# A change to a kernel

A Trainium2 kernel in Tile. Each change is traced through the code before it is run; then its result is given, and at the end why.

## The inputs

From the reference program:

~~~python
D_MODEL = 2048
BATCH = 1
SEQ = 256
DEPTH = 2
CHUNK = 64
EPS = 1e-6
D_POOL = D_MODEL // 2
POOL_WINDOWS = (2, 4, 8, 16)
N_POOL_GROUPS = len(POOL_WINDOWS)
POOL_GROUP = D_POOL // N_POOL_GROUPS
D_CONV = D_MODEL // 2
CONV_K = 31
D_AB_IN = D_POOL + 2 * D_CONV
D_SHORT = D_MODEL
SHORT_K = 3
D_FF = 4 * D_MODEL
N_EVEN = (DEPTH + 1) // 2
N_ODD = DEPTH // 2
DEPTH_2 = 1
N_ATT_HEADS = 8
HEAD_DIM = 128
ATT_WIDTH = N_ATT_HEADS * HEAD_DIM
MOBA_BLOCK = 256
MOBA_TOPK = 3
Q_CHUNK = 128
N_SGU_GROUPS = 8
SGU_GROUP_DIM = 128
SGU_WIDTH = N_SGU_GROUPS * SGU_GROUP_DIM
SGU_CHUNK = 128
IN_SPLITS = (ATT_WIDTH, ATT_WIDTH, ATT_WIDTH, ATT_WIDTH,
             SGU_WIDTH, SGU_WIDTH, SGU_WIDTH,
             D_MODEL, D_MODEL)
IN_WIDTH = 4 * ATT_WIDTH + 3 * SGU_WIDTH + 2 * D_MODEL
NEG_INF = -1e30
_drawn_inputs = setup_inputs
def setup_inputs(seed=0):
    out = dict(first_inputs(seed))
    for name, value in second_inputs(seed + 1).items():
        if name != "x":
            out[name + "_2"] = value
    return out
def setup_inputs(seed=0):
    import zlib
    import numpy as np
    out = dict(_drawn_inputs(seed))
    spreads = {}
    factors = {'ffn_pre_g': 2.84,
     'ffn_post_g': 3.299,
     'conv_ln_g': 4.443,
     'conv_ln_b': 5.141,
     'norm_g_2': 8.0,
     'q_norm_g_2': 30.011,
     'k_norm_g_2': 30.722,
     'sgu_norm_g_2': 27.69,
     'b_spatial_2': 5.959}
    for name, (base, spread) in spreads.items():
        noise = np.random.default_rng([zlib.crc32(name.encode()), seed]).standard_normal(out[name].shape)
        drawn = base * np.exp(spread * noise) if base else spread * noise
        out[name] = __import__('jax').numpy.asarray(drawn.astype(out[name].dtype))
    for name, factor in factors.items():
        out[name] = (out[name] * factor).astype(out[name].dtype)
    return out
~~~

## The kernel

This version passes the check below. Parts that the changes do not touch are left out, as marked.

~~~python
from collections import deque
import numpy as np
import concourse.bacc as bacc
import concourse.bass as bass
import concourse.tile as tile
from concourse import mybir
from concourse.bass_utils import run_bass_kernel_spmd
F32 = mybir.dt.float32
F32R = mybir.dt.float32r
AF = mybir.ActivationFunctionType
ALU = mybir.AluOpType
AX = mybir.AxisListType
P = 128
S = 256
D = 2048
KT = D // P
HALF = 1024
EPS = 1e-6
TAPS = 31
NB = 6
NRAW = 4
NTMP = 10
WINDOWS = (2, 4, 8, 16)
NEG = -1e30
def stream():
    out = []
    def fm(arr, units, grouped=False):
        if grouped:
            out.extend(("g4", arr, tuple(units[:4]), i) for i in range(8))
            units = units[4:]
        for u in units:
            out.extend(("fm", arr, u, h) for h in range(2))
    def ffn(l):
        def f1(c):
            fm(f"w1_{l}", [c * 8 + i for i in range(8)], grouped=(c == 0))
        def f2(c):
            out.extend(("w2", f"w2_{l}", c, d) for d in range(16))
        f1(0)
        for c in range(1, 8):
            f1(c)
            f2(c - 1)
        f2(7)
    fm("ab_in", [8 + b * 8 + j for j in range(7) for b in range(2)], grouped=True)
    out.extend(("raw", "ab_u", blk, i) for blk in range(2) for i in range(8))
    fm("ab_in", [15, 23])
    out.extend(("pool", "pool", 0, h) for h in range(2))
    for h in range(2):
        out.extend(("fm", "ab_out", d, h) for d in range(16))
    ffn(0)
    fm("sc_in", [b * 16 + j for j in range(16) for b in (1, 2, 0)], grouped=True)
    fm("sc_out", list(range(16)), grouped=True)
    ffn(1)
# ... lines 53 to 62 left out
VEC = {}
def _vec(name, n):
    VEC[name] = (sum(v[1] for v in VEC.values()), n)
# ... lines 66 to 69 left out
NV = sum(v[1] for v in VEC.values())
class Body:
    def __init__(self, tc, aps):
# ... lines 73 to 78 left out
        self.hooks, self.bg = deque(), deque()
        self.hold = False
        self.rate = 1
    def dma(self, upto):
        live = [j for j in self.halves if j >= self.cur and self.seq[j][0] == "raw"]
        while self.loaded < min(upto, self.n, min(live + [self.n]) + NRAW):
            t = self.rawp.tile([P, HALF], F32, name="raw", tag="raw")
            self.nc.sync.dma_start(t, self.a["w"][self.loaded])
            self.raws[self.loaded] = t
            self.loaded += 1
    def prep(self, upto):
        while self.prepped < min(upto, self.n):
            j = self.prepped
            self.dma(j + 1)
            if j not in self.raws:
                break
            raw = self.raws.pop(j)
            self.prepped += 1
            if self.seq[j][0] == "raw":
                self.halves[j] = raw
                self.dma(self.prepped + NRAW)
                continue
            h = self.hp.tile([P, HALF], F32R, name="wh", tag="wh")
            l = self.hp.tile([P, HALF], F32R, name="wl", tag="wl")
            self.nc.scalar.activation(h, raw, AF.Copy)
            self.nc.vector.tensor_tensor(l, raw, h.bitcast(F32), ALU.subtract)
            self.halves[j] = (h, l)
            if self.cur:
                self.dma(self.prepped + NRAW)
    def flush(self):
        todo, self.pending = self.pending, []
        for f in todo:
            rest = f()
            if callable(rest):
                self.waiting.append(rest)
        if not self.hold:
            todo, self.waiting = self.waiting, []
            for f in todo:
                f()
    def run_late(self):
        todo, self.late = self.late, []
        for f in todo:
            f()
    def take(self, key, n=1):
        for i in range(n):
            assert self.seq[self.cur + i][0] == key[0] and self.seq[self.cur + i][1] == key[1], (
                key, self.seq[self.cur + i])
        if self.hooks:
            self.hooks.popleft()()
        self.flush()
        self.prep(self.cur + NB)
        self.run_late()
        budget = n * self.rate
        while self.bg and budget > 0:
            budget -= self.bg.popleft()() or 0
        got = [self.halves.pop(self.cur + i) for i in range(n)]
        self.cur += n
        return got
    def mm(self, ps, wt, i, xs, k, first, last, wide=True):
        h, l = wt[0][:, i * P:(i + 1) * P], wt[1][:, i * P:(i + 1) * P]
        te = self.nc.tensor
        if wide:
            te.matmul(ps[:, 0:512], h, xs[:, k, 0:512], start=first, stop=False)
            te.matmul(ps[:, 256:512], l, xs[:, k, 0:256], start=False, stop=last)
        else:
            te.matmul(ps[:, 0:256], h, xs[:, k, 0:256], start=first, stop=False)
            te.matmul(ps[:, 0:256], h, xs[:, k, 256:512], start=False, stop=False)
            te.matmul(ps[:, 0:256], l, xs[:, k, 0:256], start=False, stop=last)
    def bank(self, name="ps"):
        return self.psp.tile([P, 512], F32, name=name, tag="ps")
    def unit(self, key, xs, evac, wide=True, nh=2, k0=0):
        got = self.take(key, nh)
        ps = self.bank()
        n = nh * 8
        for k in range(n):
            self.mm(ps, got[k // 8], k % 8, xs, k0 + k, k == 0, k == n - 1, wide)
        self.pending.append(lambda: evac(ps))
    def group(self, key, fill, evacs, wide=True, first=False):
        xs = self.xs
        if first:
            for k in range(0, KT, 2):
                self.nc.sync.dma_start(self.x[:, k:k + 2], self.a["x"][:, k:k + 2])
                fill(k)
                fill(k + 1)
                if k < 12:
                    self.prep(k // 2 + 1)
        ps = [self.bank() for _ in range(4)]
        for i in range(8):
            h, l = self.take(("g4", key[1]))[0]
            for e in range(2):
                k = 2 * i + e
                if not first:
                    fill(k)
                for u in range(4):
                    o = (e * 4 + u) * P
                    self.mm(ps[u], (h[:, o:o + P], l[:, o:o + P]), 0, xs, k, k == 0, k == KT - 1, wide)
        for u in range(4):
            self.pending.append(lambda u=u: evacs[u](ps[u]))
    def as_group(self, key, evac, fill=None):
        xs = self.xs
        ps = [self.bank() for _ in range(2)]
        te = self.nc.tensor
        for i in range(8):
# ... lines 182 to 195 left out
        ps = [self.bank() for _ in range(2)]
# ... lines 197 to 204 left out
    def tmp(self, name="tmp", w=S):
        return self.tp.tile([P, w], F32, name=name, tag="tmp")
    def small(self, n, name="sm"):
        return self.sp.tile([P, n], F32, name=name, tag=f"sm{n}", bufs={1: 2, 2: 14, 8: 16, 16: 6}[n])
    def v(self, name, i, n=1):
        o = VEC[name][0]
        return self.vec[:, o + i:o + i + n]
    def add_halves(self, out, ps):
        t = self.tmp("half")
        self.nc.scalar.activation(t, ps[:, 0:256], AF.Copy)
        self.nc.vector.tensor_tensor(out, ps[:, 256:512], t, ALU.add)
    def split(self, hi, lo, src):
        self.nc.scalar.activation(hi, src, AF.Copy)
        self.late.append(lambda: self.nc.vector.tensor_tensor(lo, src, hi.bitcast(F32), ALU.subtract))
    def stat(self, acc, src, k):
        if k == 0:
            self.nc.scalar.activation(acc, src, AF.Square)
        else:
            q = self.tmp("sq")
            self.nc.scalar.activation(q, src, AF.Square)
            self.nc.vector.tensor_tensor(acc, acc, q, ALU.add)
    def token_sums(self, tiles):
        ps = self.bank("ssq")
        n = len(tiles)
        for i, t in enumerate(tiles):
            for b in range(2):
                self.nc.tensor.matmul(ps[:, b:b + 1], t[:, b * P:(b + 1) * P], self.cst["ones"][:, 0:1],
                                      start=i == 0 and b == 0, stop=i == n - 1 and b == 1)
        return ps[:, 0:2]
    def rsqrt(self, ssq, n, w, name="rs", pool_tile=None):
        ve = self.nc.vector
        a, y, t = self.small(w), self.small(w), self.small(w)
        out = pool_tile if pool_tile is not None else self.small(w, name)
        ve.tensor_scalar(a, ssq, 1.0 / n, EPS, ALU.mult, ALU.add)
        self.nc.scalar.activation(t, a, AF.Sqrt)
        ve.reciprocal(y, t)
        u = self.small(w)
        ve.tensor_tensor(u, y, y, ALU.mult)
        w2 = self.small(w)
        ve.scalar_tensor_tensor(w2, u, -0.5, a, ALU.mult, ALU.mult)
        ve.scalar_tensor_tensor(out, w2, 1.5, y, ALU.add, ALU.mult)
        return out
    def bcast(self, col):
        dg = self.tmp("diag")
        for b in range(2):
            self.nc.vector.tensor_scalar(dg[:, b * P:(b + 1) * P], self.cst["ident"], col[:, b:b + 1], None, ALU.mult)
        ps = self.bank("bc")
        self.nc.tensor.matmul(ps[:, 0:256], self.cst["ones"], dg, start=True, stop=True)
        return ps[:, 0:256]
    def warm(self, func):
        d = self.small(1, "warm")
        self.nc.scalar.activation(d, self.cst["ones"][:, 0:1], func)
    def fill_plain(self, g):
        def fill(k):
            hi, lo = self.xs[:, k, 0:256], self.xs[:, k, 256:512]
            self.nc.scalar.activation(hi, self.x[:, k], AF.Copy, scale=g[:, k:k + 1])
            self.nc.vector.scalar_tensor_tensor(lo, self.x[:, k], g[:, k:k + 1], hi.bitcast(F32),
                                                ALU.mult, ALU.subtract)
        return fill
    def fill_post(self, rps, g):
        m, plain = self.m, self.fill_plain(g)
        def fill(k):
            t = self.tmp("upd")
            self.nc.vector.tensor_tensor(t, m[:, k], rps, ALU.mult)
            self.nc.vector.tensor_tensor(self.x[:, k], self.x[:, k], t, ALU.add)
            plain(k)
        return fill
    def prenorm_hooks(self, gap=1):
        acc = self.accp.tile([P, S], F32, name="acc", tag="acc")
        self.hold = True
        def h0():
            for k in range(KT):
                self.stat(acc, self.x[:, k], k)
        def h1():
            ssq = self.token_sums([acc])
            self.rsqrt(ssq, D, 2, pool_tile=self.rcol)
        def h2():
            ps = self.bcast(self.rcol)
            self.nc.scalar.activation(self.rbc, ps, AF.Copy)
            self.hold = False
        nop = [lambda: None] * gap
        self.hooks.extend([h0] + nop + [h1] + nop + [h2])
    def post_rms(self, tiles, fold=None):
        ssq = self.token_sums(tiles)
        ve = self.nc.vector
        if fold is None:
            return self.rsqrt(ssq, D, 2)
        f2 = self.small(2)
        ve.tensor_tensor(f2, fold, fold, ALU.mult)
        s2 = self.small(2)
        ve.tensor_tensor(s2, ssq, f2, ALU.mult)
        y = self.rsqrt(s2, D, 2)
        out = self.small(2)
        ve.tensor_tensor(out, y, fold, ALU.mult)
        return out
    def m_stat(self, d, g):
        m, gain = self.m, lambda: self.nc.scalar.activation(m[:, d], m[:, d], AF.Copy, scale=g[:, d:d + 1])
        if d == 0:
            self.acc = self.accp.tile([P, S], F32, name="acc", tag="acc")
            self.nc.scalar.activation(self.acc, m[:, d], AF.Square)
            gain()
            return
        q = self.tmp("sq")
        self.nc.scalar.activation(q, m[:, d], AF.Square)
        gain()
        if d == KT - 1:
            self.sq_last = q
            return
        self.late.append(lambda: self.nc.vector.tensor_tensor(self.acc, self.acc, q, ALU.add))
        if d == KT - 3:
            self.warm(AF.Sqrt)
    def end_phase(self, fold=None):
        self.flush()
        self.run_late()
        return self.bcast(self.post_rms([self.acc, self.sq_last], fold))
    def mixer0(self):
        nc, tc, xs, m = self.nc, self.tc, self.xs, self.m
        ve, sc, te = nc.vector, nc.scalar, nc.tensor
        with tc.tile_pool(name="l0", bufs=1) as p, tc.tile_pool(name="l0r", bufs=3) as pr:
            ut = p.tile([P, 2, 1024], F32, name="ut")
            win = p.tile([P, 4, 384], F32, name="win")
            nc.scalar.dma_start(win, self.a["win"])
            cv = p.tile([P, 8, S], F32, name="cv")
            xp = p.tile([P, 8, 512], F32R, name="xp")
            st = {}
            def ev_u(c):
                def f(ps):
                    for b in range(2):
                        sc.activation(ut[:, b, c * 512:(c + 1) * 512], ps[b], AF.Copy, scale=self.rcol[:, b:b + 1])
                return f
# ... lines 335 to 341 left out
            def ev_v(j):
                def f(ps):
                    t = pr.tile([P, TAPS - 1 + S], F32, name="vt", tag="vt", bufs=8)
                    st["v", j] = t
                    ve.memset(t[:, 0:TAPS - 1], 0.0)
                    ve.tensor_tensor(t[:, TAPS - 1:], ps[:, 0:256], self.rbc, ALU.mult)
                return f
            def ev_g(j):
                def f(ps):
                    t = st["v", j]
                    s, sg = self.tmp("gs"), self.tmp("sig")
                    ve.tensor_tensor(s, ps[:, 0:256], self.rbc, ALU.mult)
                    sc.activation(sg, s, AF.Sigmoid)
                    self.late.append(lambda: ve.tensor_tensor(t[:, TAPS - 1:], t[:, TAPS - 1:], sg, ALU.mult))
                    self.bg.append(lambda: tap0(j, t))
                    self.bg.extend([lambda k=k: tap(j, t, k) for k in range(1, TAPS)])
                    self.bg.append(lambda: total(j))
                    if j == 7:
                        self.bg.extend(norm)
                return f
            def tap0(j, t):
                ve.tensor_scalar(cv[:, j], t[:, 0:S], self.v("conv_w", j * TAPS), self.v("conv_b", j),
                                 ALU.mult, ALU.add)
                return 1
            def tap(j, t, k):
                ve.scalar_tensor_tensor(cv[:, j], t[:, k:k + S], self.v("conv_w", j * TAPS + k), cv[:, j],
                                        ALU.mult, ALU.add)
                return 1
            def total(j):
                if j == 0:
                    st["ln"] = self.lnp.tile([P, 512], F32, name="ln")
                te.matmul(st["ln"][:, 0:256], self.cst["ones"], cv[:, j], start=j == 0, stop=j == 7)
            def center(j):
                ve.scalar_tensor_tensor(cv[:, j], st["ln"][:, 0:256], -1.0 / 1024, cv[:, j], ALU.mult, ALU.add)
                q = st["q", j] = self.tmp("sq")
                sc.activation(q, cv[:, j], AF.Square)
                return 1
            def var(j):
                te.matmul(st["ln"][:, 256:512], self.cst["ones"], st["q", j], start=j == 0, stop=j == 7)
            def ln_rs():
                row = self.sp.tile([1, S], F32, name="row", tag="row")
                sc.activation(row, st["ln"][0:1, 256:512], AF.Copy)
                ps = self.bank("lnv")
                for b in range(2):
                    te.matmul(ps[:, b:b + 1], row[:, b * P:(b + 1) * P], self.cst["ones"][0:1, 0:1],
                              start=b == 0, stop=b == 1)
                st["rs"] = self.rsqrt(ps[:, 0:2], 1024, 2)
                return 4
            def ln_bc():
                st["rb"] = self.accp.tile([P, S], F32, name="lnr", tag="lnr")
                sc.activation(st["rb"], self.bcast(st["rs"]), AF.Copy)
                self.warm(AF.Silu)
                return 2
            def act(j):
                t, y = self.tmp("ln"), self.tmp("ys")
                ve.tensor_tensor(t, cv[:, j], st["rb"], ALU.mult)
                sc.activation(y, t, AF.Silu, bias=self.v("ln_b", j), scale=self.v("ln_g", j))
                self.split(xs[:, 8 + j, 0:256], xs[:, 8 + j, 256:512], y)
                return 2
            norm = [lambda: center(0)]
            for i in range(1, 8):
                norm += [lambda i=i: center(i), lambda i=i: var(i - 1)]
            norm += [lambda: var(7), ln_rs, ln_bc] + [lambda j=j: act(j) for j in range(8)]
            g = self.v("mix_pre", 0, 16)
            acc = self.accp.tile([P, S], F32, name="acc", tag="acc")
            plain = self.fill_plain(g)
            def fill(k):
                plain(k)
                self.stat(acc, self.x[:, k], k)
            key = ("fm", "ab_in")
            self.hold = True
            self.group(key, fill, [ev_v(0), ev_g(0), ev_v(1), ev_g(1)], wide=False, first=True)
            self.rsqrt(self.token_sums([acc]), D, 2, pool_tile=self.rcol)
            sc.activation(self.rbc, self.bcast(self.rcol), AF.Copy)
            self.hold = False
            self.rate = 3
            for j in range(2, 7):
                self.unit(key, xs, ev_v(j), wide=False)
                self.unit(key, xs, ev_g(j), wide=False)
            for k in range(KT):
                sc.activation(m[:, k], self.x[:, k], AF.Copy, scale=g[:, k:k + 1])
            self.rate = 10
            for c in range(2):
                self.raw_group(("raw", "ab_u"), m, ev_u(c))
            self.rate = 3
            self.unit(key, xs, ev_v(7), wide=False)
            self.unit(key, xs, ev_g(7), wide=False)
            for j in range(8):
                pool(j)
            got = self.take(("pool", "pool"), 2)
            def ev_pool(i, ps):
                t = self.tmp("mix")
# ... lines 434 to 447 left out
                def f(ps):
                    ve.tensor_tensor(m[:, d], m[:, d], ps[:, 0:256], ALU.add)
                    self.m_stat(d, self.v("mix_post", 0, 16))
# ... lines 451 to 463 left out
    def ffn(self, l, rps):
        nc, m = self.nc, self.m
        ve, sc = nc.vector, nc.scalar
        with self.tc.tile_pool(name=f"ffn{l}", bufs=2) as p:
            hid = {}
            def ev1(c, i):
                def f(ps):
                    if i == 0:
                        hid[c] = p.tile([P, 8, 512], F32R, name="hid", tag="hid")
                    s = p.tile([P, S], F32, name="s", tag="s", bufs=10)
                    self.add_halves(s, ps)
                    def rest():
                        a, q = self.tmp("relu"), self.tmp("a2")
                        ve.scalar_tensor_tensor(a, s, 0.0, self.rbc, ALU.max, ALU.mult)
                        sc.activation(q, a, AF.Square)
                        self.split(hid[c][:, i, 0:256], hid[c][:, i, 256:512], q)
                    return rest
                return f
            def f1(c, first=0):
                for i in range(first, 8):
                    self.unit(("fm", f"w1_{l}"), self.xs, ev1(c, i))
            def ev2(c, d):
                def f(ps):
                    if c == 0:
                        sc.activation(m[:, d], ps[:, 0:256], AF.Copy)
                    else:
                        ve.tensor_tensor(m[:, d], m[:, d], ps[:, 0:256], ALU.add)
                    ve.tensor_tensor(m[:, d], m[:, d], ps[:, 256:512], ALU.add)
                    if c == 7:
                        self.m_stat(d, self.v("ffn_post", 16 * l, 16))
                return f
            def f2(c):
                for d in range(16):
                    self.unit(("w2", f"w2_{l}"), hid[c], ev2(c, d), nh=1)
            fill = self.fill_post(rps, self.v("ffn_pre", 16 * l, 16))
            self.group(("fm", f"w1_{l}"), fill, [ev1(0, i) for i in range(4)])
            self.prenorm_hooks()
            f1(0, 4)
# ... lines 502 to 506 left out
    def mixer1(self, rps):
        nc, m, xs = self.nc, self.m, self.xs
        ve, sc = nc.vector, nc.scalar
        with self.tc.tile_pool(name="sc", bufs=4) as p:
            st = {}
            r2 = p.tile([P, S], F32, name="r2", bufs=1)
            def ev_c(j):
                def f(ps):
                    st["c", j] = p.tile([P, S], F32, name="c", tag="c")
                    self.add_halves(st["c", j], ps)
                return f
            def ev_u(j):
                def f(ps):
                    s = p.tile([P, S], F32, name="u", tag="u")
                    self.add_halves(s, ps)
                    ve.tensor_tensor(s, s, st["c", j], ALU.mult)
                    def rest():
                        if j == 0:
                            ve.tensor_tensor(r2, self.rbc, self.rbc, ALU.mult)
                        t = p.tile([P, 2 + S], F32, name="cu", tag="cu")
                        ve.memset(t[:, 0:2], 0.0)
                        ve.tensor_tensor(t[:, 2:], s, r2, ALU.mult)
                        o = st["o", j] = p.tile([P, S], F32, name="co", tag="co")
                        ve.tensor_scalar(o, t[:, 0:S], self.v("sc_w", 3 * j), None, ALU.mult)
                        for k in (1, 2):
                            ve.scalar_tensor_tensor(o, t[:, k:k + S], self.v("sc_w", 3 * j + k), o,
                                                    ALU.mult, ALU.add)
                    return rest
                return f
            def ev_b(j):
                def f(ps):
                    s = p.tile([P, S], F32, name="b", tag="b")
                    self.add_halves(s, ps)
                    return lambda: ve.tensor_tensor(m[:, j], s, st["o", j], ALU.mult)
# ... lines 541 to 545 left out
            self.prenorm_hooks()
            for e in evs[4:]:
                self.unit(key, xs, e)
            def ev_o(d):
                def f(ps):
                    self.add_halves(m[:, d], ps)
                    self.m_stat(d, self.v("mix_post", 16, 16))
                return f
            self.flush()
            self.run_late()
            key = ("fm", "sc_out")
            self.group(key, self.fill_split(m), [ev_o(d) for d in range(4)])
            for d in range(4, 16):
                self.unit(key, xs, ev_o(d))
            return self.end_phase(fold=self.rcol)
    def hybrid(self, rps):
        nc, tc, m, xs, cst = self.nc, self.tc, self.m, self.xs, self.cst
        ve, sc, te = nc.vector, nc.scalar, nc.tensor
        att, su = m[:, 0:8], m[:, 8:16]
        ss8 = lambda: self.small(8)
        scale = 128.0 ** -0.5
        st = {}
        pb = tc.tile_pool(name="b2", bufs=1)
        p0 = pb.__enter__()
        vb = p0.tile([P, 2, 1024], F32, name="vb")
        with tc.tile_pool(name="att", bufs=2) as p:
            qk = {w: p.tile([P, 8, S], F32, name=w, bufs=1) for w in "qk"}
            v = p.tile([P, 2, 1024], F32, name="v", bufs=1)
            def ev_qk(w, c):
                def f(ps):
                    t = [p.tile([P, 512], F32, name="tok", tag="tok", bufs=4) for _ in range(2)]
# ... lines 577 to 579 left out
                    for b in range(2):
                        q = p.tile([P, 512], F32, name="tsq", tag="tsq", bufs=1)
                        sc.activation(q, t[b], AF.Square)
                        ve.tensor_reduce(ss[:, 4 * b:4 * b + 4], q.rearrange("p (h d) -> p h d", h=4),
                                         AX.X, ALU.add)
                    def norm():
                        r8 = self.rcol[:, :, None].to_broadcast([P, 2, 4])
                        halves = lambda a: a.rearrange("p (b h) -> p b h", b=2)
# ... lines 588 to 607 left out
                def f(ps):
                    for b in range(2):
                        sc.activation(dst[:, b, c * 512:(c + 1) * 512], ps[b], AF.Copy,
                                      scale=self.rcol[:, b:b + 1])
                return f
            def scores(h):
# ... lines 614 to 616 left out
                t = p.tile([P, 384], F32, name="lg", tag="lg")
# ... lines 618 to 631 left out
            def turn_p(h):
# ... lines 633 to 635 left out
                t = st["pt", h] = p.tile([P, 384], F32, name="pt", tag="pt")
# ... lines 637 to 666 left out
        pxa = tc.tile_pool(name="xab", bufs=1)
        px = pxa.__enter__()
        xa = px.tile([P, 8, 512], F32R, name="xa")
        xb = px.tile([P, 8, 512], F32R, name="xb")
        with tc.tile_pool(name="sgu", bufs=1) as p:
            wt = p.tile([P, 8, P], F32, name="wt")
            bs = p.tile([P, 8, P], F32, name="bs")
# ... lines 674 to 677 left out
            ss = p.tile([P, 16], F32, name="ss")
# ... lines 679 to 681 left out
            def ssq_v(b, c):
                q = p.tile([P, 512], F32, name="q", tag="q")
# ... lines 684 to 692 left out
                ve.scalar_tensor_tensor(sl, sl, st["rs"][:, 8 * b + g:8 * b + g + 1], cst["gs"], ALU.mult, ALU.mult)
# ... lines 694 to 709 left out
            def ev_ub(j):
                def f(ps):
                    s = self.tmp("ub")
                    self.add_halves(s, ps)
                    ve.tensor_tensor(s, s, self.rbc, ALU.mult)
                    sc.activation(su[:, j], s, AF.Gelu_apprx_tanh)
                return f
            def ev_z(src, dst, j):
                def f(ps):
                    s, z = self.tmp("z"), self.tmp("sz")
                    self.add_halves(s, ps)
                    ve.tensor_tensor(s, s, self.rbc, ALU.mult)
                    sc.activation(z, s, AF.Silu)
                    def g():
                        ve.tensor_tensor(z, z, src[:, j], ALU.mult)
                        sc.activation(dst[:, j, 0:256], z, AF.Copy)
                        ve.tensor_tensor(dst[:, j, 256:512], z, dst[:, j, 0:256].bitcast(F32), ALU.subtract)
                    self.late.append(g)
# ... lines 728 to 741 left out
        with tc.tile_pool(name="gate", bufs=2) as p:
            def ev_gate(w):
                def f(ps):
                    s = self.tmp("g")
                    self.add_halves(s, ps)
                    ve.tensor_tensor(s, s, self.rbc, ALU.mult)
                    z = st["gate", w] = p.tile([P, S], F32, name="gate" + w, tag="gate" + w)
                    sc.activation(z, s, AF.Sigmoid)
                return f
            def ev_proj(w, d):
                def f(ps):
                    s = self.tmp("y")
                    self.add_halves(s, ps)
                    if w == "a":
                        ve.tensor_tensor(m[:, d], s, st["gate", w], ALU.mult)
                    else:
                        ve.tensor_tensor(s, s, st["gate", w], ALU.mult)
                        ve.tensor_tensor(m[:, d], m[:, d], s, ALU.add)
# ... lines 760 to 765 left out
            def ev_out(d):
                def f(ps):
                    t = p.tile([P, S], F32, name="res", tag="res", bufs=4)
                    ve.tensor_tensor(t, self.x[:, d], ps[:, 0:256], ALU.add)
                    ve.tensor_tensor(t, t, ps[:, 256:512], ALU.add)
                    nc.sync.dma_start(self.a["out"][:, d], t)
# ... lines 772 to 781 left out
    def drain(self):
        while self.bg:
            self.bg.popleft()()
        self.run_late()
    def fill_split(self, src):
        def fill(k):
            hi, lo = self.xs[:, k, 0:256], self.xs[:, k, 256:512]
            self.nc.scalar.activation(hi, src[:, k], AF.Copy)
            self.nc.vector.tensor_tensor(lo, src[:, k], hi.bitcast(F32), ALU.subtract)
        return fill
    def build(self):
        nc, tc, a = self.nc, self.tc, self.a
        with tc.tile_pool(name="base", bufs=1) as base, \
                tc.tile_pool(name="raw", bufs=NRAW) as self.rawp, \
                tc.tile_pool(name="wts", bufs=NB) as self.hp, \
                tc.tile_pool(name="tmp", bufs=NTMP) as self.tp, \
                tc.tile_pool(name="small", bufs=4) as self.sp, \
                tc.tile_pool(name="acc", bufs=2) as self.accp, \
                tc.tile_pool(name="ps", bufs=7, space=bass.MemoryType.PSUM) as self.psp, \
                tc.tile_pool(name="ln", bufs=1, space=bass.MemoryType.PSUM) as self.lnp:
            self.x = base.tile([P, KT, S], F32, name="x")
            self.m = base.tile([P, KT, S], F32, name="m")
            self.xs = base.tile([P, KT, 512], F32R, name="xs")
            self.vec = base.tile([P, NV], F32, name="vec")
            self.rbc = base.tile([P, S], F32, name="rbc")
            self.rcol = base.tile([P, 2], F32, name="rcol")
            cst = base.tile([P, NC], F32, name="cst")
            self.cst = {}
            o = 0
            for name, w in CST:
                self.cst[name] = cst[:, o:o + w]
                o += w
            nc.scalar.dma_start(self.vec, a["vec"])
            nc.scalar.dma_start(cst[:, 0:NSHAPE], a["cst"])
            for i, w in enumerate("qks"):
                nc.scalar.dma_start(self.cst["g" + w], a["rows"][i].partition_broadcast(P))
            rps = self.mixer0()
            rps = self.ffn(0, rps)
            rps = self.mixer1(rps)
            rps = self.ffn(1, rps)
            self.hybrid(rps)
CST = (("ident", P), ("ones", P), ("mask", 2 * P), ("gq", P), ("gk", P), ("gs", P))
NC = sum(w for _, w in CST)
NSHAPE = NC - 3 * P
# ... lines 826 to 838 left out
def columns(a):
    return np.asarray(a).reshape(-1, P).T
def weight_stream(i):
    def fm(w):
        kt, n = w.shape[0] // P, w.shape[1] // P
        return w.reshape(kt // 8, 8, P, n, P).transpose(3, 0, 2, 1, 4)
    in2 = i["w_in_2"][0]
    pw = i["pool_w"][0].reshape(2, 2, 2, P, 2, P)
    src = {"ab_in": fm(i["ab_w_in"][0]), "ab_out": fm(i["ab_w_out"][0]),
           "pool": pw.transpose(0, 3, 1, 4, 2, 5)[None],
           "sc_in": fm(i["sc_w_in"][0]), "sc_out": fm(i["sc_w_out"][0]),
           "in2": fm(in2), "pa": fm(i["w_proj_a_2"][0]), "pb": fm(i["w_proj_b_2"][0]),
           "out2": fm(i["w_out_2"][0])}
    by_row = {n: w.reshape(8, 2, P, -1, 512).transpose(3, 0, 2, 1, 4)
              for n, w in (("in2", in2), ("ab_u", i["ab_w_in"][0]))}
# ... lines 854 to 858 left out
    for j, (kind, name, a, b) in enumerate(seq):
        if kind == "g4":
            for q, u in enumerate(a):
                out[j].reshape(P, 2, 4, P)[:, :, q] = src[name][u, b // 4, :, 2 * (b % 4):2 * (b % 4) + 2]
            continue
        part = (by_row[name] if kind in ("as", "raw") else src[name])[a, b]
        out[j].reshape(part.shape)[...] = part
    return out
def arrays(i):
    x = i["x"][0].reshape(S, KT, P).transpose(2, 1, 0)
    cols = {"mix_pre": columns(i["mix_pre_g"]), "mix_post": columns(i["mix_post_g"]),
            "ffn_pre": columns(i["ffn_pre_g"]), "ffn_post": columns(i["ffn_post_g"]),
# ... lines 871 to 880 left out
def kernel(**inputs):
    ins = arrays({n: np.asarray(v) for n, v in inputs.items()})
    nc = bacc.Bacc("TRN2", target_bir_lowering=False, num_devices=1)
    aps = {n: nc.dram_tensor(f"{n}_dram", list(v.shape), mybir.dt.from_np(v.dtype), kind="ExternalInput").ap()
           for n, v in ins.items()}
    aps["out"] = nc.dram_tensor("out_dram", [P, KT, S], F32, kind="ExternalOutput").ap()
# ... lines 887 to 889 left out
    got = r.results[0]["out_dram"]
    return np.ascontiguousarray(got.transpose(2, 1, 0)).reshape(1, S, D)
~~~

## The check

Each version is built for the chip and then run in the instruction-level simulator with its race detector on. The run must end, and the outputs must be finite and agree with the reference within bounds. A version can fail by a data race, a semaphore race, a deadlock, NaN or inf, wrong values, a read of memory that it has not written, or a refusal by the build. The simulator fills memory that was never written with NaN and refuses most reads of bytes that still belong to an earlier tile. Tile gives a tile its slot at its first write; tiles of one tag take their slots in the order in which the code first writes them, while other ready work may be reordered; a deadlock over slots is found when the kernel is built.

## Change 1, to the kernel above

~~~diff
--- before.py
+++ after.py
@@ -19,6 +19,8 @@
 TAPS = 31
 NB = 6
 NRAW = 4
+VG_FIRST = 12
+VG_RAW = 3
 NTMP = 10
 WINDOWS = (2, 4, 8, 16)
 NEG = -1e30
@@ -40,9 +42,11 @@
             f1(c)
             f2(c - 1)
         f2(7)
-    fm("ab_in", [8 + b * 8 + j for j in range(7) for b in range(2)], grouped=True)
+    vg = [8 + b * 8 + j for j in range(8) for b in range(2)]
+    fm("ab_in", vg[:VG_FIRST], grouped=True)
     out.extend(("raw", "ab_u", blk, i) for blk in range(2) for i in range(8))
-    fm("ab_in", [15, 23])
+    fm("ab_in", vg[VG_FIRST:16 - VG_RAW])
+    out.extend(("raw", "ab_in", u, h) for u in vg[16 - VG_RAW:] for h in range(2))
     out.extend(("pool", "pool", 0, h) for h in range(2))
     for h in range(2):
         out.extend(("fm", "ab_out", d, h) for d in range(16))
@@ -83,7 +87,9 @@
         live = [j for j in self.halves if j >= self.cur and self.seq[j][0] == "raw"]
         while self.loaded < min(upto, self.n, min(live + [self.n]) + NRAW):
             t = self.rawp.tile([P, HALF], F32, name="raw", tag="raw")
-            self.nc.sync.dma_start(t, self.a["w"][self.loaded])
+            for o in range(0, HALF, HALF if self.loaded else HALF // 2):
+                sl = slice(o, o + (HALF if self.loaded else HALF // 2))
+                self.nc.sync.dma_start(t[:, sl], self.a["w"][self.loaded][:, sl])
             self.raws[self.loaded] = t
             self.loaded += 1
     def prep(self, upto):
@@ -100,8 +106,10 @@
                 continue
             h = self.hp.tile([P, HALF], F32R, name="wh", tag="wh")
             l = self.hp.tile([P, HALF], F32R, name="wl", tag="wl")
-            self.nc.scalar.activation(h, raw, AF.Copy)
-            self.nc.vector.tensor_tensor(l, raw, h.bitcast(F32), ALU.subtract)
+            for o in range(0, HALF, HALF if j else HALF // 2):
+                sl = slice(o, o + (HALF if j else HALF // 2))
+                self.nc.scalar.activation(h[:, sl], raw[:, sl], AF.Copy)
+                self.nc.vector.tensor_tensor(l[:, sl], raw[:, sl], h[:, sl].bitcast(F32), ALU.subtract)
             self.halves[j] = (h, l)
             if self.cur:
                 self.dma(self.prepped + NRAW)
@@ -151,17 +159,25 @@
         ps = self.bank()
         n = nh * 8
         for k in range(n):
-            self.mm(ps, got[k // 8], k % 8, xs, k0 + k, k == 0, k == n - 1, wide)
+            if key[0] == "raw":
+                self.nc.tensor.matmul(ps[:, 0:256], got[k // 8][:, k % 8 * P:(k % 8 + 1) * P], xs[:, k0 + k],
+                                      start=k == 0, stop=k == n - 1)
+            else:
+                self.mm(ps, got[k // 8], k % 8, xs, k0 + k, k == 0, k == n - 1, wide)
         self.pending.append(lambda: evac(ps))
-    def group(self, key, fill, evacs, wide=True, first=False):
+    def group(self, key, fill, evacs, wide=True, first=None):
         xs = self.xs
         if first:
             for k in range(0, KT, 2):
                 self.nc.sync.dma_start(self.x[:, k:k + 2], self.a["x"][:, k:k + 2])
                 fill(k)
                 fill(k + 1)
-                if k < 12:
+                if k < 2 * NB:
                     self.prep(k // 2 + 1)
+                if k == 6:
+                    self.load_consts()
+                for e in range(2 if k else 0):
+                    first(k - 2 + e)
         ps = [self.bank() for _ in range(4)]
         for i in range(8):
             h, l = self.take(("g4", key[1]))[0]
@@ -172,6 +188,8 @@
                 for u in range(4):
                     o = (e * 4 + u) * P
                     self.mm(ps[u], (h[:, o:o + P], l[:, o:o + P]), 0, xs, k, k == 0, k == KT - 1, wide)
+            if first and i == 5:
+                first(KT)
         for u in range(4):
             self.pending.append(lambda u=u: evacs[u](ps[u]))
     def as_group(self, key, evac, fill=None):
@@ -231,19 +249,55 @@
                 self.nc.tensor.matmul(ps[:, b:b + 1], t[:, b * P:(b + 1) * P], self.cst["ones"][:, 0:1],
                                       start=i == 0 and b == 0, stop=i == n - 1 and b == 1)
         return ps[:, 0:2]
-    def rsqrt(self, ssq, n, w, name="rs", pool_tile=None):
+    def rsqrt0(self, ssq, n, w):
         ve = self.nc.vector
-        a, y, t = self.small(w), self.small(w), self.small(w)
-        out = pool_tile if pool_tile is not None else self.small(w, name)
+        a, t, y = self.small(w), self.small(w), self.small(w)
         ve.tensor_scalar(a, ssq, 1.0 / n, EPS, ALU.mult, ALU.add)
         self.nc.scalar.activation(t, a, AF.Sqrt)
+        ve.tensor_scalar(a, a, -0.5, None, ALU.mult)
         ve.reciprocal(y, t)
+        return y, a
+    def newton(self, y, a, out, w):
+        ve = self.nc.vector
         u = self.small(w)
-        ve.tensor_tensor(u, y, y, ALU.mult)
-        w2 = self.small(w)
-        ve.scalar_tensor_tensor(w2, u, -0.5, a, ALU.mult, ALU.mult)
-        ve.scalar_tensor_tensor(out, w2, 1.5, y, ALU.add, ALU.mult)
+        if w == 2:
+            for b in range(2):
+                ve.tensor_scalar(u[:, b:b + 1], a[:, b:b + 1], y[:, b:b + 1], y[:, b:b + 1], ALU.mult, ALU.mult)
+        else:
+            ve.tensor_tensor(u, y, y, ALU.mult)
+            ve.tensor_tensor(u, u, a, ALU.mult)
+        ve.scalar_tensor_tensor(out, u, 1.5, y, ALU.add, ALU.mult)
         return out
+    def rsqrt(self, ssq, n, w, out=None):
+        y, a = self.rsqrt0(ssq, n, w)
+        return self.newton(y, a, self.small(w) if out is None else out, w)
+    def rsqrt_bcast(self, ssq, n, fold=None):
+        nc, ve = self.nc, self.nc.vector
+        if fold is not None:
+            f2, s2 = self.small(2), self.small(2)
+            ve.tensor_tensor(f2, fold, fold, ALU.mult)
+            ve.tensor_tensor(s2, ssq, f2, ALU.mult)
+            ssq = s2
+        y, a = self.rsqrt0(ssq, n, 2)
+        y0 = y
+        if fold is not None:
+            y0 = self.small(2)
+            ve.tensor_tensor(y0, y, fold, ALU.mult)
+        dg = self.dgp.tile([P, 512], F32R, name="dg", tag="dg")
+        ps = self.bank("bc")
+        for b in range(2):
+            nc.scalar.activation(dg[:, b * P:(b + 1) * P], self.cst["ident"], AF.Copy, scale=y0[:, b:b + 1])
+        nc.tensor.matmul(ps[:, 0:256], self.ones_r, dg[:, 0:256], start=True, stop=False)
+        out = self.newton(y, a, self.small(2), 2)
+        if fold is not None:
+            y1 = self.small(2)
+            ve.tensor_tensor(y1, out, fold, ALU.mult)
+            out = y1
+        for b in range(2):
+            ve.scalar_tensor_tensor(dg[:, 256 + b * P:384 + b * P], self.cst["ident"], out[:, b:b + 1],
+                                    dg[:, b * P:(b + 1) * P].bitcast(F32), ALU.mult, ALU.subtract)
+        nc.tensor.matmul(ps[:, 0:256], self.ones_r, dg[:, 256:512], start=False, stop=True)
+        return ps[:, 0:256]
     def bcast(self, col):
         dg = self.tmp("diag")
         for b in range(2):
@@ -253,7 +307,7 @@
         return ps[:, 0:256]
     def warm(self, func):
         d = self.small(1, "warm")
-        self.nc.scalar.activation(d, self.cst["ones"][:, 0:1], func)
+        self.nc.scalar.activation(d, self.one, func)
     def fill_plain(self, g):
         def fill(k):
             hi, lo = self.xs[:, k, 0:256], self.xs[:, k, 256:512]
@@ -277,26 +331,13 @@
                 self.stat(acc, self.x[:, k], k)
         def h1():
             ssq = self.token_sums([acc])
-            self.rsqrt(ssq, D, 2, pool_tile=self.rcol)
+            self.rsqrt(ssq, D, 2, out=self.rcol)
         def h2():
             ps = self.bcast(self.rcol)
             self.nc.scalar.activation(self.rbc, ps, AF.Copy)
             self.hold = False
         nop = [lambda: None] * gap
         self.hooks.extend([h0] + nop + [h1] + nop + [h2])
-    def post_rms(self, tiles, fold=None):
-        ssq = self.token_sums(tiles)
-        ve = self.nc.vector
-        if fold is None:
-            return self.rsqrt(ssq, D, 2)
-        f2 = self.small(2)
-        ve.tensor_tensor(f2, fold, fold, ALU.mult)
-        s2 = self.small(2)
-        ve.tensor_tensor(s2, ssq, f2, ALU.mult)
-        y = self.rsqrt(s2, D, 2)
-        out = self.small(2)
-        ve.tensor_tensor(out, y, fold, ALU.mult)
-        return out
     def m_stat(self, d, g):
         m, gain = self.m, lambda: self.nc.scalar.activation(m[:, d], m[:, d], AF.Copy, scale=g[:, d:d + 1])
         if d == 0:
@@ -316,14 +357,13 @@
     def end_phase(self, fold=None):
         self.flush()
         self.run_late()
-        return self.bcast(self.post_rms([self.acc, self.sq_last], fold))
+        return self.rsqrt_bcast(self.token_sums([self.acc, self.sq_last]), D, fold)
     def mixer0(self):
         nc, tc, xs, m = self.nc, self.tc, self.xs, self.m
         ve, sc, te = nc.vector, nc.scalar, nc.tensor
         with tc.tile_pool(name="l0", bufs=1) as p, tc.tile_pool(name="l0r", bufs=3) as pr:
             ut = p.tile([P, 2, 1024], F32, name="ut")
             win = p.tile([P, 4, 384], F32, name="win")
-            nc.scalar.dma_start(win, self.a["win"])
             cv = p.tile([P, 8, S], F32, name="cv")
             xp = p.tile([P, 8, 512], F32R, name="xp")
             st = {}
@@ -353,9 +393,12 @@
                     ve.tensor_tensor(s, ps[:, 0:256], self.rbc, ALU.mult)
                     sc.activation(sg, s, AF.Sigmoid)
                     self.late.append(lambda: ve.tensor_tensor(t[:, TAPS - 1:], t[:, TAPS - 1:], sg, ALU.mult))
-                    self.bg.append(lambda: tap0(j, t))
-                    self.bg.extend([lambda k=k: tap(j, t, k) for k in range(1, TAPS)])
-                    self.bg.append(lambda: total(j))
+                    if j % 2 == 0:
+                        return
+                    pair = ((j - 1, st["v", j - 1]), (j, t))
+                    self.bg.extend([lambda a=a: tap0(*a) for a in pair])
+                    self.bg.extend([lambda k=k, a=a: tap(*a, k) for k in range(1, TAPS) for a in pair])
+                    self.bg.extend([lambda a=a: total(a[0]) for a in pair])
                     if j == 7:
                         self.bg.extend(norm)
                 return f
@@ -371,61 +414,71 @@
                 if j == 0:
                     st["ln"] = self.lnp.tile([P, 512], F32, name="ln")
                 te.matmul(st["ln"][:, 0:256], self.cst["ones"], cv[:, j], start=j == 0, stop=j == 7)
+            def mean():
+                st["mean"] = self.accp.tile([P, S], F32, name="mean", tag="lnr")
+                sc.activation(st["mean"], st["ln"][:, 0:256], AF.Copy, scale=1.0 / 1024)
+                self.warm(AF.Sqrt)
+                return 1
             def center(j):
-                ve.scalar_tensor_tensor(cv[:, j], st["ln"][:, 0:256], -1.0 / 1024, cv[:, j], ALU.mult, ALU.add)
+                ve.tensor_tensor(cv[:, j], cv[:, j], st["mean"], ALU.subtract)
                 q = st["q", j] = self.tmp("sq")
                 sc.activation(q, cv[:, j], AF.Square)
                 return 1
             def var(j):
                 te.matmul(st["ln"][:, 256:512], self.cst["ones"], st["q", j], start=j == 0, stop=j == 7)
             def ln_rs():
-                row = self.sp.tile([1, S], F32, name="row", tag="row")
+                row = self.sp.tile([1, S], F32, name="row", tag="row", bufs=1)
                 sc.activation(row, st["ln"][0:1, 256:512], AF.Copy)
                 ps = self.bank("lnv")
                 for b in range(2):
                     te.matmul(ps[:, b:b + 1], row[:, b * P:(b + 1) * P], self.cst["ones"][0:1, 0:1],
                               start=b == 0, stop=b == 1)
-                st["rs"] = self.rsqrt(ps[:, 0:2], 1024, 2)
-                return 4
-            def ln_bc():
                 st["rb"] = self.accp.tile([P, S], F32, name="lnr", tag="lnr")
-                sc.activation(st["rb"], self.bcast(st["rs"]), AF.Copy)
+                sc.activation(st["rb"], self.rsqrt_bcast(ps[:, 0:2], 1024), AF.Copy)
                 self.warm(AF.Silu)
-                return 2
+                return 6
             def act(j):
                 t, y = self.tmp("ln"), self.tmp("ys")
                 ve.tensor_tensor(t, cv[:, j], st["rb"], ALU.mult)
                 sc.activation(y, t, AF.Silu, bias=self.v("ln_b", j), scale=self.v("ln_g", j))
                 self.split(xs[:, 8 + j, 0:256], xs[:, 8 + j, 256:512], y)
                 return 2
-            norm = [lambda: center(0)]
+            norm = [mean, lambda: center(0)]
             for i in range(1, 8):
                 norm += [lambda i=i: center(i), lambda i=i: var(i - 1)]
-            norm += [lambda: var(7), ln_rs, ln_bc] + [lambda j=j: act(j) for j in range(8)]
+            norm += [lambda: var(7), ln_rs] + [lambda j=j: act(j) for j in range(8)]
             g = self.v("mix_pre", 0, 16)
             acc = self.accp.tile([P, S], F32, name="acc", tag="acc")
             plain = self.fill_plain(g)
-            def fill(k):
-                plain(k)
-                self.stat(acc, self.x[:, k], k)
+            def stats(k):
+                if k == 0:
+                    self.warm(AF.Sqrt)
+                if k < KT:
+                    self.stat(acc, self.x[:, k], k)
+                    return
+                for k in (KT - 2, KT - 1):
+                    self.stat(acc, self.x[:, k], k)
+                sc.activation(self.ones_r, self.cst["ones"], AF.Copy)
+                self.rsqrt(self.token_sums([acc]), D, 2, out=self.rcol)
+                sc.activation(self.rbc, self.bcast(self.rcol), AF.Copy)
+                self.warm(AF.Sigmoid)
             key = ("fm", "ab_in")
-            self.hold = True
-            self.group(key, fill, [ev_v(0), ev_g(0), ev_v(1), ev_g(1)], wide=False, first=True)
-            self.rsqrt(self.token_sums([acc]), D, 2, pool_tile=self.rcol)
-            sc.activation(self.rbc, self.bcast(self.rcol), AF.Copy)
-            self.hold = False
+            raw = ("raw", "ab_in")
+            evs = [e(j) for j in range(8) for e in (ev_v, ev_g)]
+            self.group(key, plain, evs[:4], wide=False, first=stats)
             self.rate = 3
-            for j in range(2, 7):
-                self.unit(key, xs, ev_v(j), wide=False)
-                self.unit(key, xs, ev_g(j), wide=False)
+            for e in evs[4:VG_FIRST]:
+                self.unit(key, xs, e, wide=False)
             for k in range(KT):
                 sc.activation(m[:, k], self.x[:, k], AF.Copy, scale=g[:, k:k + 1])
+            nc.sync.dma_start(win, self.a["win"])
             self.rate = 10
             for c in range(2):
                 self.raw_group(("raw", "ab_u"), m, ev_u(c))
-            self.rate = 3
-            self.unit(key, xs, ev_v(7), wide=False)
-            self.unit(key, xs, ev_g(7), wide=False)
+            for i, e in enumerate(evs[VG_FIRST:]):
+                is_raw = VG_FIRST + i >= 16 - VG_RAW
+                self.rate = 8 if is_raw else 3
+                self.unit(raw if is_raw else key, m if is_raw else xs, e, wide=False)
             for j in range(8):
                 pool(j)
             got = self.take(("pool", "pool"), 2)
@@ -484,6 +537,9 @@
                     self.unit(("fm", f"w1_{l}"), self.xs, ev1(c, i))
             def ev2(c, d):
                 def f(ps):
+                    if c == 7 and d == 15:
+                        ve.tensor_tensor(m[:, d], m[:, d], ps[:, 0:256], ALU.add)
+                        return self.m_stat(d, self.v("ffn_post", 16 * l, 16))
                     if c == 0:
                         sc.activation(m[:, d], ps[:, 0:256], AF.Copy)
                     else:
@@ -494,7 +550,7 @@
                 return f
             def f2(c):
                 for d in range(16):
-                    self.unit(("w2", f"w2_{l}"), hid[c], ev2(c, d), nh=1)
+                    self.unit(("w2", f"w2_{l}"), hid[c], ev2(c, d), nh=1, wide=(c, d) != (7, 15))
             fill = self.fill_post(rps, self.v("ffn_pre", 16 * l, 16))
             self.group(("fm", f"w1_{l}"), fill, [ev1(0, i) for i in range(4)])
             self.prenorm_hooks()
@@ -548,7 +604,10 @@
                 self.unit(key, xs, e)
             def ev_o(d):
                 def f(ps):
-                    self.add_halves(m[:, d], ps)
+                    if d == 15:
+                        sc.activation(m[:, d], ps[:, 0:256], AF.Copy)
+                    else:
+                        self.add_halves(m[:, d], ps)
                     self.m_stat(d, self.v("mix_post", 16, 16))
                 return f
             self.flush()
@@ -556,7 +615,7 @@
             key = ("fm", "sc_out")
             self.group(key, self.fill_split(m), [ev_o(d) for d in range(4)])
             for d in range(4, 16):
-                self.unit(key, xs, ev_o(d))
+                self.unit(key, xs, ev_o(d), wide=d < 15)
             return self.end_phase(fold=self.rcol)
     def hybrid(self, rps):
         nc, tc, m, xs, cst = self.nc, self.tc, self.m, self.xs, self.cst
@@ -568,6 +627,8 @@
         pb = tc.tile_pool(name="b2", bufs=1)
         p0 = pb.__enter__()
         vb = p0.tile([P, 2, 1024], F32, name="vb")
+        for i, w in enumerate("qks"):
+            nc.sync.dma_start(cst["g" + w], self.a["rows"][i].partition_broadcast(P))
         with tc.tile_pool(name="att", bufs=2) as p:
             qk = {w: p.tile([P, 8, S], F32, name=w, bufs=1) for w in "qk"}
             v = p.tile([P, 2, 1024], F32, name="v", bufs=1)
@@ -789,6 +850,10 @@
             self.nc.scalar.activation(hi, src[:, k], AF.Copy)
             self.nc.vector.tensor_tensor(lo, src[:, k], hi.bitcast(F32), ALU.subtract)
         return fill
+    def load_consts(self):
+        nc, a = self.nc, self.a
+        nc.sync.dma_start(self.cst_all[:, 0:NSHAPE], a["cst"])
+        nc.sync.dma_start(self.vec[:, 32:], a["vec"][:, 32:])
     def build(self):
         nc, tc, a = self.nc, self.tc, self.a
         with tc.tile_pool(name="base", bufs=1) as base, \
@@ -797,6 +862,7 @@
                 tc.tile_pool(name="tmp", bufs=NTMP) as self.tp, \
                 tc.tile_pool(name="small", bufs=4) as self.sp, \
                 tc.tile_pool(name="acc", bufs=2) as self.accp, \
+                tc.tile_pool(name="dg", bufs=1) as self.dgp, \
                 tc.tile_pool(name="ps", bufs=7, space=bass.MemoryType.PSUM) as self.psp, \
                 tc.tile_pool(name="ln", bufs=1, space=bass.MemoryType.PSUM) as self.lnp:
             self.x = base.tile([P, KT, S], F32, name="x")
@@ -805,16 +871,16 @@
             self.vec = base.tile([P, NV], F32, name="vec")
             self.rbc = base.tile([P, S], F32, name="rbc")
             self.rcol = base.tile([P, 2], F32, name="rcol")
-            cst = base.tile([P, NC], F32, name="cst")
+            self.cst_all = cst = base.tile([P, NC], F32, name="cst")
             self.cst = {}
+            self.one = base.tile([P, 1], F32, name="one")
+            nc.vector.memset(self.one, 1.0)
+            self.ones_r = base.tile([P, P], F32R, name="ones_r")
             o = 0
             for name, w in CST:
                 self.cst[name] = cst[:, o:o + w]
                 o += w
-            nc.scalar.dma_start(self.vec, a["vec"])
-            nc.scalar.dma_start(cst[:, 0:NSHAPE], a["cst"])
-            for i, w in enumerate("qks"):
-                nc.scalar.dma_start(self.cst["g" + w], a["rows"][i].partition_broadcast(P))
+            nc.scalar.dma_start(self.vec[:, 0:32], a["vec"][:, 0:32])
             rps = self.mixer0()
             rps = self.ffn(0, rps)
             rps = self.mixer1(rps)
@@ -861,7 +927,7 @@
             for q, u in enumerate(a):
                 out[j].reshape(P, 2, 4, P)[:, :, q] = src[name][u, b // 4, :, 2 * (b % 4):2 * (b % 4) + 2]
             continue
-        part = (by_row[name] if kind in ("as", "raw") else src[name])[a, b]
+        part = (by_row[name] if name in by_row and kind != "fm" else src[name])[a, b]
         out[j].reshape(part.shape)[...] = part
     return out
 def arrays(i):
~~~

### Trace

1. Hunks in order.
 - Constants VG_FIRST=12, VG_RAW=3.
 - `stream` reorders the v/g halves and adds six ("raw","ab_in") halves.
 - `dma` and `prep` split item 0 in two.
 - `unit` gets a raw branch.
 - `group` calls `first(k)` and `load_consts`.
 - `rsqrt` becomes `rsqrt0` plus `newton`; new `rsqrt_bcast` with pool `dg` (one slot, tag "dg") and `ones_r`.
 - `warm` reads `self.one`; `post_rms` is gone.
 - mixer0: taps in pairs, new `mean`, merged `ln_rs`, `stats`, win DMA moved.
 - The last units of ffn and sc_out are narrow.
 - Row gains are loaded in hybrid; vec is loaded in two parts; `weight_stream` picks its source by name.

2. Stream against takes. vg = 8,16,9,17,...,15,23 and `evs` = v0,g0,v1,g1,...,v7,g7, the same order. The group takes four units as g4, `evs[4:12]` takes eight fm units, then 16 raw ab_u halves, then index 12 with `VG_FIRST + i >= 16 - VG_RAW`: 12>=13 is false, so fm. Indices 13, 14 and 15 are raw, two halves each. The assert in `take` holds for each.

3. Weight bytes for raw ab_in. Is `by_row["ab_in"]` looked up? `name in by_row and kind != "fm"`: by_row holds in2 and ab_u only, so ab_in goes to `src`, whose [u, h] is [P, 8, P]. Slice `k % 8 * P` is the k-tile that the fm form uses. in2 of kind "as" still gets by_row, and g4 is handled earlier.

4. Raw slots (NRAW=4). Call the first raw ab_in half R. The fm take at R-2 runs `prep(R+4)`. Once R is in `halves`, `min(live)+NRAW` = R+4, so R..R+3 hold the four slots. The take at R wants R+4, which is not loaded, and breaks; it pops R and R+1. The take at R+2 loads R+4 and R+5 into slots whose matmuls are already written. The take at R+4 may load R+6 and R+7, the pool halves. The take at R+6 has no live raw and loads on. `halves.pop` never misses and no slot waits on later code. At the ab_u end, 16 and 17 (fm) load while 14 and 15 live, and 18 loads at the take of 15. This closes.

5. Raw operands. `matmul(ps[:, 0:256], raw F32, xs[:, k0 + k])` with xs = m gives F32 [P,128] and [P,256]. m is filled with x*g before raw_group, and printed evacuations write m only in ab_out, after the raw units. `ev_v` and `ev_g` read only 0:256.

6. First group. k=0: `range(0)`; k=2: first(0), first(1); k=14: first(12), first(13). After i=5, first(16) does 14 and 15, then token sums. acc is started at k==0. Preps go 1..6 for k=0..10, filling NB=6. PSUM: 4 group banks, ssq and bc make 6 of 7. Evacuations come at the next take, after rbc is written, so dropping `hold` is harmless.

7. Constants before first read. `warm` reads `one`, memset in build. `load_consts` at k==6 writes columns 0..511: ident, ones and mask. The first cst read is in stats(16). `plain` needs mix_pre; the early load covers vec 0:32. The `_vec` lines are left out, so whether mix_pre sits there is not shown; 16 columns are read from it and `cols` lists mix_pre first. The gains gq, gk and gs are now written at the head of hybrid, before att and sgu. win is loaded before pool(j). `ones_r` is written in stats(16), before any `rsqrt_bcast`.

8. Newton. `rsqrt0` turns a into -0.5a after Sqrt reads it; Tile orders that write after the read. For w=2, `a*y*y`, then (u+1.5)*y = y(1.5-0.5ay²), as before. Two pointer scalars are both F32. For w = 8 or 16 the product is formed in two steps. Tiles per `rsqrt` call fall from six to five. Hidden calls passing a fourth positional name cannot be seen.

9. `rsqrt_bcast`. dg columns 0:256 get the F32R-rounded ident*y0, and 256:512 get ident*y1 minus those. For b=1 the slice is 384:512, right. The first matmul has start=True and the second start=False over the same 256 columns, with no other writer of that bank, so has_written adds: per the Trainium skill's PSUM page, a matmul without first_mm accumulates where the bit is set. The sum of the two is y1. With fold, s2 = ssq*fold² and y1 = out*fold, as the removed `post_rms` had. One PSUM input per vector instruction holds in `ssq * f2`. The single dg slot is reused only after the earlier matmuls.

10. LayerNorm. Pair order: tap0 both, then taps alternate, then total(j-1), total(j); start at 0 and stop at 7 keep order. The gating of v happens in `late`, run before bg in the same take, so tap0 sees gated data. `mean` = sum/1024 copied to tag lnr, and rb takes the second lnr slot (bufs 2). var(0) starts on the ln bank's other columns and clears only bits; the totals are finished.

11. Does act overwrite xs[:, 8+j] too early? `norm` is queued only from ev_g(7), flushed at the pool take after the last reader of x's xs. Is it done before ab_out's second half? After ev_g(7): 62 taps, 1 mean, 8 centers, 6 for ln_rs and 16 for acts make 93. The pool take spends 2*8=16 and sixteen takes at 8 spend 128, enough if the rate stays. The hidden mixer0 lines may set a rate or call `drain`. The old count needed at least 61 against 6+48=54 at rate 3, so the hidden lines already do something there.

12. tmp slots at the higher rate: a take of budget 8 emits four acts, so four ys wait for `late`, plus ln and evacuation tiles, under 10. A full drain holds eight ys and one ln, nine, as before.

13. Narrow last units. (7,15) uses `wide=False`, so all three products land in 0:256, and ev2 adds only that and calls m_stat once. sc_out d=15 copies 0:256 likewise. Both return None, so `flush` keeps nothing.

14. Space. dg adds 2048 bytes, ones_r 512, one a few; `row` drops from four slots to one, giving back 3072. There is no net growth. PSUM stays 7+1.

15. Item 0 in halves: `range(0, 1024, 512)` writes both halves of raw, h and l, and other items take one trip. Nothing is left unwritten.

16. Weighing. No printed line yields a fault. The riskiest access is xs[:, 8+j] against ab_out's second half, closed if the printed rate of 8 stays, giving 144 against 93; the early vec 0:32 and hidden rsqrt callers are smaller unseen risks. The forecast is that the check passes.

Verdict before the run: it passes the check (chance of passing: 82 in 100).

### Result

The version passed the check.

## Why change 1 passed

A near version read memory that it had not written, or went out of bounds:

~~~text
RuntimeError: Attempt to read data for sbuf tensor cst_88 (id: 12) accessed memory that's uninitialized
~~~

From that version to this one:

~~~diff
--- before.py
+++ after.py
@@ -308,5 +308,5 @@
     def warm(self, func):
         d = self.small(1, "warm")
-        self.nc.scalar.activation(d, self.cst["ones"][:, 0:1], func)
+        self.nc.scalar.activation(d, self.one, func)
     def fill_plain(self, g):
         def fill(k):
@@ -874,4 +874,6 @@
             self.cst_all = cst = base.tile([P, NC], F32, name="cst")
             self.cst = {}
+            self.one = base.tile([P, 1], F32, name="one")
+            nc.vector.memset(self.one, 1.0)
             self.ones_r = base.tile([P, P], F32R, name="ones_r")
             o = 0
~~~

The constants used to be loaded in `build`, before `mixer0`. Now `load_consts` runs only at `if k == 6:` inside `group`, while `for e in range(2 if k else 0): first(k - 2 + e)` already calls `first(0)` at k == 2. There `stats(0)` runs `self.warm(AF.Sqrt)`, a read that the code writes ahead of the DMA into `self.cst_all[:, 0:NSHAPE]`.

The near version let `warm` read `self.cst["ones"][:, 0:1]`, a column of the tile `cst`. Its message, an uninitialized read of `cst_88`, names that tile; the instruction is not named, but `stats(0)` is very likely the reader, since the two versions differ only in the source of `warm` and in the new tile. The present version reads `self.one`, filled by `nc.vector.memset(self.one, 1.0)` in `build` before `mixer0`. Tile orders a read after writes that come before it in the code; it cannot supply a write that the code places later. That rule follows from the code order and the message.

The other printed `cst` reads of `mixer0` follow the load: `stats(KT)` runs after i == 5 of the matmul loop, once `load_consts` has been written.

On a chip. No chip run of this version is shown, and a pass in the simulator leaves that open.

The trace in hindsight. The forecast was right. Step 7 decided it: "`warm` reads `one`, memset in build", together with "The first cst read is in stats(16)". It did not spell out that `stats(0)` at k == 2 precedes the load at k == 6, and step 16 ranked `xs[:, 8+j]` as the riskier place. Recounted: 62 + 1 + 8 + 6 + 16 = 93 against 16 + 128 = 144 if the rate stays 8, and 2048 + 512 bytes added against 3072 returned. Step 11 rested on left-out lines for the rate, and step 7 on the left-out `_vec` lines for the place of mix_pre; the pass settles the place of mix_pre for this check, but not the rate.

To carry over. When a change moves a constant load from setup into a loop, find the trip that issues it and list every helper call written before it, warm-up activations included; each needs bytes already written, even where its result is never used.
